# Hybrid block: forget-gated attention, SSD and linear recurrence with residual output

A Trainium2 kernel in Tile, and a series of changes to it. Each change is traced through the code, then its result is given.

The kernel normalises x, keeps it transposed as high and low F32R halves in `uh` and `ul`, and forms every input projection from three matmuls per 128-row slice of `w_in`. The projections feed convolutions, a chunked state-space scan (`ssd_unit`), a gated linear recurrence and causal attention with cumulative forget gates, and intermediate results pass through DRAM tiles. `sweep` is a generator that multiplies branch outputs by `w_out` in PSUM and adds the residual; its first pass is interleaved with attention by `fill`. Matmuls run on the tensor engine, transcendentals on the scalar engine, and elementwise work on the vector and GpSimd engines. Tile generates the semaphores and hands out the slots of each pool's tags, so reads, writes and slot reuse are ordered by tile dependencies.

## The inputs

The reference program's inputs, by name, type and shape:

~~~text
x: float32 [1, 2048, 1024]
norm_g: float32 [1, 1024]
w_in: float32 [1, 1024, 5656]
q_norm_g: float32 [1, 64]
k_norm_g: float32 [1, 64]
forget_b: float32 [1, 8]
ssd_conv_w: float32 [1, 4, 1536]
ssd_conv_b: float32 [1, 1536]
ssd_dt_bias: float32 [1, 16]
ssd_a_log: float32 [1, 16]
ssd_d: float32 [1, 16]
ssd_norm_g: float32 [1, 1024]
lru_conv_w: float32 [1, 4, 512]
lru_conv_b: float32 [1, 512]
lru_w_a: float32 [1, 8, 64, 64]
lru_b_a: float32 [1, 512]
lru_w_x: float32 [1, 8, 64, 64]
lru_b_x: float32 [1, 512]
lru_lambda: float32 [1, 512]
w_out: float32 [1, 2048, 1024]
~~~

## The kernel

This version passes the check below. Parts that the changes do not touch are left out, as marked.

~~~python
from contextlib import ExitStack
import concourse.bass as bass
import concourse.tile as tile
from concourse import mybir
from concourse.masks import make_identity
from concourse._compat import with_exitstack
F32 = mybir.dt.float32
F32R = mybir.dt.float32r
I32 = mybir.dt.int32
BF16 = mybir.dt.bfloat16
AF = mybir.ActivationFunctionType
ALU = mybir.AluOpType
AX = mybir.AxisListType
PSUM = bass.MemoryType.PSUM
DRAM = bass.MemoryType.DRAM
P = 128
S = 2048
D = 1024
NT = S // P
KD = D // P
EPS = 1e-6
C_Q, C_K, C_V, C_ZA, C_F, C_ZS, C_X, C_DT, C_XL, C_ZL = (
    0, 512, 1024, 1536, 2048, 2056, 3080, 4616, 4632, 5144)
NEG = -1.0e30
NSL = 9
NQ = 4
QB = 5
ZPOOL = True
LORD = "x0 x1 z0 g0 x2 z1 g1 x3 z2 z3 g2 g3"
LAG = 4
HP = 700
AHEAD = 1
NDV = 3
UP, DOWN = (0, 1, 2, 3, 4, 5, 6, 7), (7, 6, 5, 4, 3, 2, 1, 0)
ORD = (DOWN,) + (UP,) * 6 + (DOWN,)
XB = 8
GM = 1
PB = (2, 3, 2, 1)
@with_exitstack
def hybrid_block(ctx, tc, x, norm_g, w_in, q_norm_g, k_norm_g, forget_b, ssd_conv_w, ssd_conv_b,
# ... lines 41 to 43 left out
    def tpool(**kw):
        if kw.get("space") is not DRAM:
            kw["reuse_waits"] = "tile"
        return tc.tile_pool(**kw)
    V, A, G, T = nc.vector, nc.scalar, nc.gpsimd, nc.tensor
# ... lines 49 to 56 left out
    def dram(name, shape, dt=F32):
        return dp.tile(shape, dt, name=name, tag=name)
# ... lines 59 to 66 left out
    zs_d = [dram(f"zs_d{g}", [S, 512]) for g in range(2)]
    acs_d = dram("acs_d", [NT, 16, P])
    c_d = dram("c_d", [8, NT, P])
    gt_d = [dram(f"gt_d{g}", [4, P, S]) for g in range(2)]
    at_d = dram("at_d", [S, 512])
    lr_d = [dram(f"lr_d{m}", [P, S]) for m in range(4)]
    def ctile(name, shape, dt=F32):
        return cp.tile(shape, dt, name=name, tag=name)
    ident = ctile("ident", [P, P])
    make_identity(nc, ident)
    ones = ctile("ones", [P, P])
    V.memset(ones, 1.0)
    tri = ctile("tri", [P, P])
    G.affine_select(out=tri, in_=ones, pattern=[[1, P]], compare_op=ALU.is_ge, fill=0.0,
                    base=0, channel_multiplier=-1)
    drow = ctile("drow", [P, 16])
    G.dma_start(drow, ssd_d[0:1, :].partition_broadcast(P))
    NV = 102
    cv = ctile("cv", [P, NV])
    ngc = ctile("ngc", [P, 8])
    eps = ctile("eps", [P, 1])
    V.memset(eps, EPS)
    CV = {}
    dt = ctile("dt", [P, NT, 16])
    etot = ctile("etot", [P, NT, 16])
    rsn = ctile("rsn", [P, NT, 2])
    lsp = ctile("lsp", [P, 4])
    nlsp = ctile("nlsp", [P, 4])
    def rsqrt(pool, y, v, n, tag):
        i1 = pool.tile([P, n], I32, name=f"{tag}_i", tag="rs_i")
        t = pool.tile([P, n], F32, name=f"{tag}_t", tag="rs_t")
        V.tensor_scalar(i1, v.bitcast(I32), 1, None, op0=ALU.logical_shift_right)
        V.tensor_scalar(y.bitcast(I32), i1, -1.0, float(0x5F3759DF), op0=ALU.mult, op1=ALU.add)
        for _ in range(3):
            V.tensor_tensor(t, y, v, op=ALU.mult)
            V.scalar_tensor_tensor(t, t, -0.5, y, op0=ALU.mult, op1=ALU.mult)
            V.scalar_tensor_tensor(y, t, 1.5, y, op0=ALU.add, op1=ALU.mult)
    def rsqrt1(pool, y, v, scale, tag):
        t = pool.tile([P, 1], F32, name=f"{tag}_t", tag="rs_t1")
        h = pool.tile([P, 1], F32, name=f"{tag}_h", tag="rs_h1")
        A.activation(t, v, AF.Sqrt, scale=scale, bias=eps)
        V.tensor_scalar(h, v, 0.5 * scale, 0.5 * EPS, op0=ALU.mult, op1=ALU.add)
        V.reciprocal(y, t)
        V.scalar_tensor_tensor(t, y, h, y, op0=ALU.mult, op1=ALU.mult)
        V.scalar_tensor_tensor(y, t, -1.5, y, op0=ALU.add, op1=ALU.mult)
    def softplus(pool, y, xin, shape, tag):
        def tmp(nm):
            return pool.tile(shape, F32, name=f"{tag}_{nm}", tag=f"sp_{nm}")
# ... lines 115 to 137 left out
    psj = pb.enter_context(tpool(name="psj", bufs=3, space=PSUM))
    wrp = pb.enter_context(tpool(name="wrp", bufs=4))
    wp = pb.enter_context(tpool(name="wp", bufs=NSL))
    uh, ul = [], []
    for tb in range(4):
        uh.append([up.tile([P, 512], F32R, name=f"uh{tb}_{k}", tag=f"uh{tb}_{k}")
                   for k in range(KD)])
        ul.append([up.tile([P, 512], F32R, name=f"ul{tb}_{k}", tag=f"ul{tb}_{k}")
                   for k in range(KD)])
    gcount = [0]
    def weights(cols, rawp=wrp, eng=V):
        n = sum(w for _, w in cols)
        i = gcount[0]
        gcount[0] += 1
        wh, wl = [], []
        for k in range(KD):
            raw = rawp.tile([P, n], F32, name=f"wr{i}_{k}", tag="wr")
            h = wp.tile([P, n], F32R, name=f"wh{i}_{k}", tag="wh")
            l = wp.tile([P, n], F32R, name=f"wl{i}_{k}", tag="wl")
            o = 0
            for c, w in cols:
                dma(raw[:, o:o + w], w_in[k * P:(k + 1) * P, c:c + w])
                o += w
            A.copy(h, raw)
            eng.tensor_tensor(l, raw, h.bitcast(F32), op=ALU.subtract)
            wh.append(h)
            wl.append(l)
        return wh, wl, n
    rtx = ExitStack()
    rtp = rtx.enter_context(tpool(name="rtp", bufs=2, side="right"))
    with tpool(name="p0", bufs=2) as p0, tpool(name="p01", bufs=1) as p01, \
            tpool(name="px", bufs=XB) as px:
        xts = {}
        def load_x(t):
            xts[t] = px.tile([P, D], F32, name=f"xt{t}", tag="xt")
            dma(xts[t], xf[t * P:(t + 1) * P, :])
        ngr = p01.tile([8, P], F32, name="ngr")
        G.dma_start(ngr[0:8, :], norm_g[0].rearrange("(k p) -> k p", p=P))
        for t in range(4):
            load_x(t)
        wx0 = weights([(C_X, 256)])
        for t in range(4, 8):
            load_x(t)
        pr = psY.tile([P, P], F32, name="pr", tag="Y")
        T.transpose(pr[:, 0:8], ngr, ident[0:8, 0:8])
        V.tensor_copy(ngc, pr[:, 0:8])
        rows = p01.tile([P, P], F32, name="rows")
        V.memset(rows, 0.0)
        r = 0
        def put(name, src, n):
            nonlocal r
            dma(rows[r:r + n, :], src)
            CV[name] = r
            r += n
# ... lines 192 to 207 left out
        def c1(name, i=0):
            j = CV[name] + i
            return cv[:, j:j + 1]
        def norm_x(tb):
            ss = p0.tile([P, 4], F32, name=f"ss{tb}", tag="ss")
            rs = p0.tile([P, 4], F32, name=f"rs{tb}", tag="rs")
            for i in range(4):
                t = tb * 4 + i
                sq = p01.tile([P, D], BF16, name=f"sq{t}", tag="sq")
# ... lines 217 to 232 left out
        for tb in range(4):
            if tb + AHEAD < 4:
                norm_x(tb + AHEAD)
            for k in range(KD):
                pt, tag = ((psY, "Y"), (pst, "pt"))[(tb * KD + k) % 5 % 2]
                pt = pt.tile([P, 512], F32, name=f"pu{tb}_{k}", tag=tag)
# ... lines 239 to 245 left out
            if tb == 0:
                pr = psY.tile([P, P], F32, name="pr2", tag="Y")
# ... lines 248 to 257 left out
    def proj_tok(w, t, name):
        wh, wl, n = w
        ps = psj.tile([P, 512], F32, name=name, tag="pj")
        h, l, sl = uh[t // 4], ul[t // 4], slice(t % 4 * P, t % 4 * P + P)
        for k in range(KD):
            T.matmul(ps[:, 0:n], h[k][:, sl], wh[k], start=(k == 0), stop=False)
            T.matmul(ps[:, 0:n], h[k][:, sl], wl[k], start=False, stop=False)
            T.matmul(ps[:, 0:n], l[k][:, sl], wh[k], start=False, stop=(k == KD - 1))
        return ps
    def proj_tok2(w, t2, name, space=None):
        wh, wl, n = w
        pp, tag = space or (psj, "pj")
        ps = pp.tile([P, 2, 256], F32, name=name, tag=tag)
        for i in range(2):
            t = t2 * 2 + i
            h, l, sl = uh[t // 4], ul[t // 4], slice(t % 4 * P, t % 4 * P + P)
            for k in range(KD):
                T.matmul(ps[:, i, :], h[k][:, sl], wh[k], start=(k == 0), stop=False)
                T.matmul(ps[:, i, :], h[k][:, sl], wl[k], start=False, stop=False)
                T.matmul(ps[:, i, :], l[k][:, sl], wh[k], start=False, stop=(k == KD - 1))
        return ps
    def proj_ch(w, m, tb, name):
        wh, wl, n = w
        ps = psj.tile([P, 512], F32, name=name, tag="pj")
        ms = slice(m * P, m * P + P)
        for k in range(KD):
            T.matmul(ps, wh[k][:, ms], uh[tb][k], start=(k == 0), stop=False)
            T.matmul(ps, wh[k][:, ms], ul[tb][k], start=False, stop=False)
            T.matmul(ps, wl[k][:, ms], uh[tb][k], start=False, stop=(k == KD - 1))
        return ps
    def group_vz(pool, vpool, p):
        cols = [(C_V + p * P, P), (C_ZA + p * P, P)]
        if p == 0:
            cols += [(C_F, 8), (C_DT, 16)]
        w = weights(cols)
        for t2 in range(8):
            vs = vpool.tile([P, 2, 2, P], F32R, name=f"vs{p}_{t2}", tag="qk")
            zt = pool.tile([P, 2, P], F32, name=f"zt{p}_{t2}", tag="zt")
            if p == 0:
                pss = [proj_tok(w, t2 * 2 + i, f"pvz{p}_{t2 * 2 + i}")[:, 0:280].unsqueeze(1)
                       for i in range(2)]
            else:
                pss = [proj_tok2(w, t2, f"pvz{p}_{t2}")]
            m = 2 // len(pss)
            for j, ps in enumerate(pss):
                ii = slice(j * m, j * m + m)
                pv = ps[:, :, 0:P].rearrange("p i (h d) -> p i h d", d=64)
                A.activation(vs[:, ii, :, 0:64], pv, AF.Copy, scale=0.5)
                V.scalar_tensor_tensor(vs[:, ii, :, 64:128], pv, 0.5,
                                       vs[:, ii, :, 0:64].bitcast(F32), op0=ALU.mult,
                                       op1=ALU.subtract)
                th = (ap1 if p else pool).tile([P, m, P], F32, name=f"th{p}_{t2}_{j}",
                                               tag="sqq")
                A.activation(th, ps[:, :, P:2 * P], AF.Tanh, scale=0.5)
                V.scalar_tensor_tensor(zt[:, ii, :], th, 1.0, ps[:, :, P:2 * P], op0=ALU.add,
                                       op1=ALU.mult)
                if p == 0:
                    V.tensor_copy(etot[:, t2 * 2 + j, 0:8], ps[:, 0, 256:264])
                    V.tensor_copy(dt[:, t2 * 2 + j, :], ps[:, 0, 264:280])
            rr = slice(t2 * 256, t2 * 256 + 256)
            dma(v_d[p][rr].rearrange("(i p) h c -> p i (h c)", p=P),
                vs.bitcast(F32).rearrange("p i h c -> p i (h c)"))
            dma(za_d[p][rr, :].rearrange("(i p) c -> p i c", p=P), zt)
    def conv(pool, ps, prev, wname, bname, m, nm, ntile, acc, tag="", rtp=None):
        rt = (rtp or pool).tile([P, 515], F32, name=f"rt{nm}", tag="rt" + tag)
        A.copy(rt[:, 3:515], ps)
        if prev is None:
            G.memset(rt[:, 0:3], 0.0)
        else:
            G.tensor_copy(rt[:, 0:3], prev[:, 512:515])
        A.activation(acc, rt[:, 3:515], AF.Identity, scale=c1(wname, 3 * ntile + m),
# ... lines 329 to 335 left out
    with tpool(name="cvp", bufs=2) as pool, tpool(name="cl", bufs=1) as cl:
        for gq in range(6):
            if gq == 3:
                ll = cl.tile([P, 4], F32, name="ll")
# ... lines 340 to 343 left out
                V.tensor_scalar(nlsp, lsp, -1.0, None, op0=ALU.mult)
            w = weights([(C_X + gq * 256, 256)]) if gq else wx0
            prev = [None, None]
            for tb in range(4):
                for mm in range(2):
# ... lines 349 to 351 left out
                    acc = pool.tile([P, 512], F32, name=f"acc{nm}", tag="acc")
                    prev[mm] = conv(pool, ps, prev[mm], "cw", "cb", m, nm, 12, acc, str(mm), rtp)
                    th = pool.tile([P, 512], F32, name=f"thx{nm}", tag="thx")
                    A.activation(th, acc, AF.Tanh)
                    V.scalar_tensor_tensor(acc, th, 1.0, acc, op0=ALU.add, op1=ALU.mult)
                    ts = slice(tb * 512, tb * 512 + 512)
                    if m >= 8:
                        dma((bt_d if m < 10 else ct_d)[m % 2][:, ts], acc)
                    if m < 10:
                        pt = pst.tile([P, 4, P], F32, name=f"ptx{nm}", tag="pt")
                        for i in range(4):
                            T.transpose(pt[:, i, :], acc[:, i * P:(i + 1) * P], ident)
                        st = pool.tile([P, 4, P], F32, name=f"st{nm}", tag="stx")
                        A.copy(st, pt)
                        if m < 8:
                            dst = xs_d[m // 4][ts, (m % 4) * P:(m % 4 + 1) * P]
                        else:
                            dst = b_d[m - 8][ts, :]
                        dma(dst.rearrange("(i p) c -> p i c", p=P), st)
    rtx.close()
    sgx = ExitStack()
    sg = sgx.enter_context(tpool(name="sg", bufs=1, side="right"))
    nacs, eacs, dec = (sg.tile([P, NT, 16], F32, name=nm) for nm in ("nacs", "eacs", "dec"))
    def gates(g1):
        dtb = g1.tile([P, 16], F32, name="dtb")
        alg = g1.tile([P, 16], F32, name="alg")
        fgb = g1.tile([P, 8], F32, name="fgb")
# ... lines 379 to 381 left out
        xd = g1.tile([P, NT, 16], F32, name="xd")
        V.tensor_tensor(xd, dt, dtb.unsqueeze(1).broadcast_to([P, NT, 16]),
                        op=ALU.add)
        fx = g1.tile([P, NT, 8], F32, name="fx")
        V.tensor_tensor(fx, etot[:, :, 0:8], fgb.unsqueeze(1).broadcast_to([P, NT, 8]),
                        op=ALU.add)
        softplus(g1, dt.rearrange("p a b -> p (a b)"), xd.rearrange("p a b -> p (a b)"),
                 [P, 256], "spd")
        A.activation(alg, alg, AF.Exp)
        V.tensor_scalar(alg, alg, -1.0, None, op0=ALU.mult)
        adt2 = g1.tile([P, 256], F32, name="adt")
        adt = adt2.rearrange("p (a b) -> p a b", b=16)
        V.tensor_tensor(adt, dt, alg.unsqueeze(1).broadcast_to([P, NT, 16]), op=ALU.mult)
        acs2 = g1.tile([P, 256], F32, name="acs")
        pa = psY.tile([P, 512], F32, name="pacs", tag="Y")
        T.matmul(pa[:, 0:256], tri, adt2, start=True, stop=True)
        V.tensor_copy(acs2, pa[:, 0:256])
        V.tensor_scalar(nacs.rearrange("p a b -> p (a b)"), pa[:, 0:256], -1.0, None,
                        op0=ALU.mult)
        pa = psY.tile([P, 512], F32, name="ptot", tag="Y")
        T.matmul(pa[:, 0:256], ones, adt2, start=True, stop=True)
        A.activation(eacs.rearrange("p a b -> p (a b)"), acs2, AF.Exp)
        A.activation(etot.rearrange("p a b -> p (a b)"), pa[:, 0:256], AF.Exp)
        V.tensor_tensor(dec.rearrange("p a b -> p (a b)"), pa[:, 0:256], acs2,
                        op=ALU.subtract)
        A.activation(dec, dec, AF.Exp)
        V.tensor_tensor(dec, dec, dt, op=ALU.mult)
        ar = g1.tile([P, 2, P], F32, name="ar")
        for h in range(2):
            pq = psY.tile([P, 512], F32, name=f"par{h}", tag="Y")
# ... lines 412 to 416 left out
        lf = g1.tile([P, P], F32, name="lf")
        softplus(g1, lf, fx2, [P, P], "spf")
        V.tensor_scalar(lf, lf, -1.0, None, op0=ALU.mult)
        pc = psY.tile([P, 512], F32, name="pc", tag="Y")
        T.matmul(pc[:, 0:P], tri, lf, start=True, stop=True)
        cc = g1.tile([P, NT, 8], F32, name="cc")
        V.tensor_copy(cc.rearrange("p a b -> p (a b)"), pc[:, 0:P])
        pc = psY.tile([P, 512], F32, name="pc2", tag="Y")
        T.matmul(pc[:, 0:P], ones, lf, start=True, stop=True)
        tt = g1.tile([P, NT, 8], F32, name="tt")
        V.tensor_copy(tt.rearrange("p a b -> p (a b)"), pc[:, 0:P])
        for t in range(1, NT):
            V.tensor_tensor(cc[:, t, :], cc[:, t, :], tt[:, t - 1, :], op=ALU.add)
            if t < NT - 1:
                V.tensor_tensor(tt[:, t, :], tt[:, t, :], tt[:, t - 1, :], op=ALU.add)
        pq = psY.tile([P, 512], F32, name="pct", tag="Y")
        T.transpose(pq[:, 0:P], cc.rearrange("p a b -> p (a b)"), ident)
        cr = g1.tile([P, P], F32, name="cr")
        V.tensor_copy(cr, pq[:, 0:P])
        for t in range(NT):
            dma(c_d[:, t, :], cr[t * 8:(t + 1) * 8, :])
    group_vz(g0, g0, 0)
    g0x.close()
    with tpool(name="lxs", bufs=2) as lxs, tpool(name="lp1", bufs=1) as lp1, tpool(name="lp", bufs=2) as pool:
        wbd = {}
        HB = 1024
        for m in range(4):
            w = weights([(C_XL + m * P, P), (C_ZL + m * P, P)], eng=G)
            prev = [None]
            for nm, src in (("a", lru_w_a), ("x", lru_w_x)):
                wh = lp1.tile([P, P], F32R, name=f"bdh{nm}{m}", tag=f"bdh{nm}")
                wl = lp1.tile([P, P], F32R, name=f"bdl{nm}{m}", tag=f"bdl{nm}")
                wt = lp1.tile([P, P], F32, name=f"bd{nm}{m}", tag="bd")
# ... lines 450 to 457 left out
            def part(tb):
                return tb // 2, slice(tb % 2 * 512, tb % 2 * 512 + 512), f"l{m}_{tb}"
            def stage_x(tb):
                hb, sl, nm = part(tb)
                if tb % 2 == 0:
                    XC[hb] = pool.tile([P, HB], F32, name=f"XC{m}_{hb}", tag="XC")
                ps = proj_ch(w, 0, tb, f"pl{nm}")
                prev[0] = conv(pool, ps, prev[0], "lw", "lb", m, nm, 4, XC[hb][:, sl])
                xh = lxs.tile([P, 512], F32R, name=f"xh{nm}", tag="xh")
                xl = lxs.tile([P, 512], F32R, name=f"xl{nm}", tag="xl")
                A.copy(xh, XC[hb][:, sl])
                G.tensor_tensor(xl, XC[hb][:, sl], xh.bitcast(F32), op=ALU.subtract)
                xp[tb] = xh, xl
            def stage_z(tb):
                hb, sl, nm = part(tb)
                if tb % 2 == 0:
                    ZZ[hb] = lp1.tile([P, HB], F32, name=f"ZZ{m}_{hb}", tag="ZZ")
                pz = proj_ch(w, 1, tb, f"pz{nm}")
                t3 = pool.tile([P, 512], F32, name=f"tz{nm}", tag="t1")
# ... lines 477 to 484 left out
            def stage_g(tb):
                hb, sl, nm = part(tb)
                if tb % 2 == 0:
                    RA[hb] = pool.tile([P, HB], F32, name=f"RA{m}_{hb}", tag="RA")
                    MM[hb] = lp1.tile([P, HB], F32, name=f"MM{m}_{hb}", tag="MM")
                xc, ra, mm, zz = XC[hb], RA[hb], MM[hb], ZZ[hb]
                xh, xl = xp.pop(tb)
                def gate(k):
                    wh, wl = wbd[k, m]
                    pg = pst.tile([P, 512], F32, name=f"pg{k}{nm}", tag="pt")
                    T.matmul(pg, wh, xh, start=True, stop=False)
                    T.matmul(pg, wl, xh, start=False, stop=False)
                    T.matmul(pg, wh, xl, start=False, stop=True)
                    return pg
# ... lines 499 to 503 left out
                t1 = pool.tile([P, 512], F32, name=f"ti{nm}", tag="t1")
                A.activation(t1, pg, AF.Tanh, scale=0.5, bias=c1("bx", m))
                V.scalar_tensor_tensor(xc[:, sl], t1, 1.0, xc[:, sl], op0=ALU.add, op1=ALU.mult)
                t2 = pool.tile([P, 512], F32, name=f"tt{nm}", tag="t1")
# ... lines 508 to 519 left out
                hcol[0] = lp1.tile([P, 1], F32, name=f"hc{m}_{hb}", tag="hc")
# ... lines 521 to 525 left out
    with tpool(name="zp", bufs=2, side="right") as pool, tpool(name="g1", bufs=1, side="right") as g1:
        for gq in range(4):
            if gq == GM:
                gates(g1)
            w = weights([(C_ZS + gq * 256, 256)], eng=G if gq < 2 else V)
            for t2 in range(8):
                zt = pool.tile([P, 2, 256], F32, name=f"zs{gq}_{t2}", tag="zs")
                ps = proj_tok2(w, t2, f"pzs{gq}_{t2}", (pst, "pt") if t2 % 5 > 2 and gq == 0 else None)
                th = pool.tile([P, 2, 256], F32, name=f"thzs{gq}_{t2}", tag="thzs")
                A.activation(th, ps, AF.Tanh, scale=0.5)
                V.scalar_tensor_tensor(zt, th, 1.0, ps, op0=ALU.add, op1=ALU.mult)
                dst = zs_d[gq // 2][t2 * 256:(t2 + 1) * 256, (gq % 2) * 256:(gq % 2 + 1) * 256]
                dma(dst.rearrange("(i p) c -> p i c", p=P), zt)
    sx = ExitStack()
    s1 = sx.enter_context(tpool(name="s1", bufs=1, side="right"))
    s2 = sx.enter_context(tpool(name="s2", bufs=2, side="right"))
    state = [None, None]
    def ssd_unit(c, g):
        u = f"{c}_{g}"
        tsl = slice(c * P, (c + 1) * P)
        hs = slice(g * 8, g * 8 + 8)
        xs = s2.tile([P, 8, 64], F32, name=f"xs{u}", tag="xs")
        zz = s1.tile([P, 512], F32, name=f"zz{u}", tag="zz")
        bm = s2.tile([P, P], F32, name=f"bm{u}", tag="bm")
        bt = s2.tile([P, P], F32, name=f"bt{u}", tag="bt")
        ct = s2.tile([P, P], F32, name=f"ct{u}", tag="ct")
        dma(xs.rearrange("p h d -> p (h d)"), xs_d[g][tsl, :])
        dma(zz, zs_d[g][tsl, :])
        dma(bm, b_d[g][tsl, :])
        dma(bt, bt_d[g][:, tsl])
        dma(ct, ct_d[g][:, tsl])
        pc = psY.tile([P, 512], F32, name=f"cb{u}", tag="Y")
        T.matmul(pc[:, 0:P], bt, ct, start=True, stop=True)
        xd = s1.tile([P, 8, 64], F32, name=f"xd{u}", tag="xd")
        G.tensor_tensor(xd, xs, dt[:, c, hs].unsqueeze(2).broadcast_to([P, 8, 64]), op=ALU.mult)
        if c < NT - 1:
            xe = s1.tile([P, 8, 64], F32, name=f"xe{u}", tag="xe")
            G.tensor_tensor(xe, xs, dec[:, c, hs].unsqueeze(2).broadcast_to([P, 8, 64]),
                            op=ALU.mult)
        py = psY.tile([P, 512], F32, name=f"py{u}", tag="Y")
        for q in range(2):
            qs = slice(g * 8 + q * 4, g * 8 + q * 4 + 4)
            ab = s2.tile([P, 4, P], F32, name=f"ab{u}_{q}", tag="ab")
            dma(ab.rearrange("p h l -> p (h l)"),
                acs_d[c:c + 1, qs, :].rearrange("c h l -> c (h l)").partition_broadcast(P))
            G.affine_select(out=ab, in_=ab, pattern=[[0, 4], [1, P]], compare_op=ALU.is_ge,
                            fill=NEG, base=0, channel_multiplier=-1)
            for e in range(4):
                i = g * 8 + q * 4 + e
                A.activation(ab[:, e, :], ab[:, e, :], AF.Exp, bias=nacs[:, c, i:i + 1])
            V.tensor_tensor(ab, ab, pc[:, 0:P].unsqueeze(1).broadcast_to([P, 4, P]),
                            op=ALU.mult)
            for e in range(4):
                o = (q * 4 + e) * 64
                T.matmul(py[:, o:o + 64], ab[:, e, :], xd[:, q * 4 + e, :], start=True, stop=True)
        y = s2.tile([P, 8, 64], F32, name=f"y{u}", tag="y")
        y2 = y.rearrange("p h d -> p (h d)")
        G.tensor_tensor(xs, xs, drow[:, hs].unsqueeze(2).broadcast_to([P, 8, 64]), op=ALU.mult)
        V.tensor_tensor(y2, py, xs.rearrange("p h d -> p (h d)"), op=ALU.add)
        if state[g] is not None:
            po = psY.tile([P, 512], F32, name=f"po{u}", tag="Y")
            T.matmul(po, ct, state[g].rearrange("p h d -> p (h d)"), start=True, stop=True)
            yo = s1.tile([P, 8, 64], F32, name=f"yo{u}", tag="yo")
            V.tensor_tensor(yo, po.rearrange("p (h d) -> p h d", d=64),
                            eacs[:, c, hs].unsqueeze(2).broadcast_to([P, 8, 64]), op=ALU.mult)
            V.tensor_tensor(y, y, yo, op=ALU.add)
        V.tensor_tensor(y2, y2, zz, op=ALU.mult)
        sq = s1.tile([P, 512], F32, name=f"sqy{u}", tag="yo")
        A.activation(sq, y2, AF.Square, accum_out=rsn[:, c, g:g + 1])
        if c < NT - 1:
            pn = psY.tile([P, 512], F32, name=f"pn{u}", tag="Y")
            T.matmul(pn, bm, xe.rearrange("p h d -> p (h d)"), start=True, stop=True)
            if state[g] is None:
                st = s1.tile([P, 8, 64], F32, name=f"st{u}", tag=f"st{g}")
                V.tensor_copy(st.rearrange("p h d -> p (h d)"), pn)
            else:
                st = state[g]
                G.tensor_tensor(st, st, etot[:, c, hs].unsqueeze(2).broadcast_to([P, 8, 64]),
                                op=ALU.mult)
                V.tensor_tensor(st.rearrange("p h d -> p (h d)"), st.rearrange("p h d -> p (h d)"),
                                pn, op=ALU.add)
            state[g] = st
        def store():
            pt = psY.tile([P, 4, P], F32, name=f"pty{u}", tag="Y")
            for i in range(4):
                T.transpose(pt[:, i, :], y2[:, i * P:(i + 1) * P], ident)
            yt = s1.tile([P, 4, P], F32, name=f"yt{u}", tag="yt")
            A.copy(yt, pt)
            dma(gt_d[g][:, :, tsl].rearrange("i p t -> p i t"), yt)
# ... lines 615 to 625 left out
    rsv = s1.tile([P, NT * 2], F32, name="rsv")
# ... lines 627 to 635 left out
    def load_head(h):
        p, b = divmod(h, 2)
        hs = slice(b * 64, b * 64 + 64)
        pool = kvB if b else kvA
        kh = pool.tile([P, S], F32R, name=f"kh{h}", tag="kh")
        vv = pool.tile([P, NT, P], F32R, name=f"vv{h}", tag="vv")
        cb = pool.tile([P, S], F32, name=f"cb{h}", tag="cb")
        dma(cb, c_d[h:h + 1].rearrange("h t l -> h (t l)").partition_broadcast(P))
        dma(kh[0:64, :].bitcast(F32), qk_d["k", "h", p][hs, :])
        dma(kh[64:128, :].bitcast(F32), qk_d["k", "l", p][hs, :])
        dma(vv.bitcast(F32), v_d[p][:, b, :].rearrange("(t p) c -> p t c", p=P))
        heads[h] = [kh, vv, cb]
    def load_q(h, sb):
        p, b = divmod(h, 2)
        hs = slice(b * 64, b * 64 + 64)
        qh = kq.tile([P, 512], F32R, name=f"qh{h}_{sb}", tag="qh")
        ql = kq.tile([P, 512], F32R, name=f"ql{h}_{sb}", tag="ql")
        sb -= sb % 2
        qs = slice(sb * 256, sb * 256 + 512)
        for u in range(2):
            dma(qh[u * 64:u * 64 + 64, :].bitcast(F32), qk_d["q", "h", p][hs, qs])
            dma(ql[u * 64:u * 64 + 64, :].bitcast(F32), qk_d["q", "l", p][hs, qs])
        heads[h][3:] = [qh, ql]
    with tpool(name="ap", bufs=2) as pool, tpool(name="ap1", bufs=1) as ap1, \
            tpool(name="qkp", bufs=QB) as qkp:
        for p in range(4):
            w = weights([(C_Q + p * P, P), (C_K + p * P, P)])
            for th in range(8 // NQ):
                ss = pool.tile([P, NQ, 8], F32, name=f"sqk{p}_{th}", tag="sqk")
                rs = pool.tile([P, NQ, 8], F32, name=f"rqk{p}_{th}", tag="rqk")
                qks = []
                for i in range(NQ):
                    t2 = th * NQ + i
                    qk = qkp.tile([P, 2, 256], F32, name=f"qk{p}_{t2}", tag="qk")
# ... lines 670 to 672 left out
                    sq = ap1.tile([P, 2, 256], F32, name=f"sq{p}_{t2}", tag="sqq")
# ... lines 674 to 679 left out
                for i, qk in enumerate(qks):
# ... lines 681 to 684 left out
                    pt = pst.tile([P, 2, 256], F32, name=f"ptq{p}_{t2}", tag="pt")
# ... lines 686 to 690 left out
                    for j, (wn, gn) in enumerate((("q", "qg"), ("k", "kg"))):
                        sh = pool.tile([P, 256], F32R, name=f"sth{p}_{t2}_{j}", tag="sth")
                        sl = pool.tile([P, 256], F32R, name=f"stl{p}_{t2}_{j}", tag="stl")
# ... lines 694 to 716 left out
    def logits(h, sb):
        sm = a2.tile([P, 2], F32, name=f"sm{h}_{sb}", tag="sm")
        u = {"L": [], "sm": sm}
        steps = []
        def chunk(i, c0):
            kh, vv, cb, qh, ql = heads[h]
            u["vv"] = vv
            qt = sb * 2 + i
            n = (qt + 1) * P
            w = min(512, n - c0)
            if c0 == 0:
                u["L"].append(a4.tile([P, S], F32, name=f"L{h}_{qt}", tag="L"))
                u["mx"] = am.tile([P, 1], F32, name=f"mx{h}_{qt}", tag="mx")
            lt, mx = u["L"][i], u["mx"]
            last = c0 + w == n
            cc = cb[:, c0:c0 + w]
            if last:
                cm = a2.tile([P, 512], F32, name=f"cm{h}_{qt}", tag="cm")
                G.affine_select(out=cm[:, 0:w], in_=cc, pattern=[[-1, w]], compare_op=ALU.is_ge,
                                fill=-NEG, base=w - P, channel_multiplier=1)
                cc = cm[:, 0:w]
            qs = slice((sb % 2) * 256 + i * P, (sb % 2) * 256 + i * P + P)
            ps = psS.tile([P, 512], F32, name=f"S{h}_{qt}_{c0}", tag="S")
            T.matmul(ps[:, 0:w], qh[:, qs], kh[:, c0:c0 + w], start=True, stop=False)
            T.matmul(ps[:, 0:w], ql[:, qs], kh[:, c0:c0 + w], start=False, stop=True)
            V.tensor_tensor_reduce(lt[:, c0:c0 + w], ps[:, 0:w], cc, 1.0,
                                   -3.0e38 if c0 == 0 else mx, ALU.subtract, ALU.max, mx)
            if last:
                V.tensor_scalar(mx, mx, -1.0, None, op0=ALU.mult)
                A.activation(lt[:, 0:n], lt[:, 0:n], AF.Exp, bias=mx, accum_out=sm[:, i:i + 1])
        def first():
            j = units.index((h, sb))
            if j % 2 == 0 and j > 0:
                load_q(h, sb)
            za = a2.tile([P, 2, 64], F32, name=f"za{h}_{sb}", tag="za")
            u["za"] = za
            p, b = divmod(h, 2)
            dma(za, za_d[p][sb * 256:(sb + 1) * 256, b * 64:b * 64 + 64].rearrange(
                "(t p) c -> p t c", p=P))
            if j % 8 == 2 and h < 7:
                load_head(h + 1)
        steps.append(first)
        for i in range(2):
            for c0 in range(0, (sb * 2 + i + 1) * P, 512):
                steps.append(lambda i=i, c0=c0: chunk(i, c0))
        return u, steps
    def attend(h, sb, u, steps, fill):
        L, sm, vv, za = u["L"], u["sm"], u["vv"], u["za"]
        V.reciprocal(sm, sm)
        zg = a2.tile([P, 2, 64], F32, name=f"zg{h}_{sb}", tag="zg")
# ... lines 767 to 769 left out
        po = psO.tile([P, 256], F32, name=f"O{h}_{sb}", tag="O")
        nk = sb * 2 + 2
        def av(kp, ph, pl):
            for jj in range(2):
                kt = kp * 2 + jj
                ca = slice(P, 256) if kt == nk - 1 else slice(0, 256)
                T.matmul(po[:, ca], vv[:, kt, :], ph[:, jj, ca], start=(kt == 0), stop=False)
                T.matmul(po[:, ca], vv[:, kt, :], pl[:, jj, ca], start=False, stop=(kt == nk - 1))
        todo = None
        done = 0
        for kp in range(sb + 1):
            pt = psT.tile([P, 2, 256], F32, name=f"T{h}_{sb}_{kp}", tag="T")
# ... lines 782 to 790 left out
            ph = a3.tile([P, 2, 256], F32R, name=f"ph{h}_{sb}_{kp}", tag="ph")
            pl = a3.tile([P, 2, 256], F32R, name=f"pl{h}_{sb}_{kp}", tag="pl")
# ... lines 793 to 807 left out
        os_ = a2.tile([P, 256], F32, name=f"os{h}_{sb}", tag="os")
        A.copy(os_, po)
        pf = psO.tile([P, 256], F32, name=f"pf{h}_{sb}", tag="O")
        ats = a2.tile([P, 2, 64], F32, name=f"ats{h}_{sb}", tag="ats")
# ... lines 812 to 818 left out
    def load_wo(ks):
        w = {}
        for j, k in enumerate(ks):
            h = wo.tile([P, D], F32R, name=f"woh{k}", tag=f"woh{j}")
            l = wo.tile([P, D], F32R, name=f"wol{k}", tag=f"wol{j}")
            row = w_out[k * P:(k + 1) * P, :]
            if j < 7:
                whole = wo.tile([P, D], F32, name=f"wor{k}", tag=f"wol{j + 1}")
                dma(whole, row)
            for n in range(2):
# ... lines 829 to 831 left out
                else:
                    raw = o1.tile([P, 512], F32, name=f"wor{k}_{n}", tag=f"mt{n}")
# ... lines 834 to 839 left out
                else:
                    A.copy(h[:, cs], raw)
                    V.tensor_tensor(l[:, cs], raw, h[:, cs].bitcast(F32),
                                    op=ALU.subtract)
            w[k] = (h, l)
        return w
    def sweep(w, psP, psX, parts, resid, dst, ts):
        ks = [k0 + i for _, k0 in parts for i in range(4)]
        def mix(t):
            tsl = slice(t * P, (t + 1) * P)
            mh = o2.tile([P, 8, P], F32R, name=f"mh{t}_{ks[0]}", tag="mh")
            ml = o2.tile([P, 8, P], F32R, name=f"ml{t}_{ks[0]}", tag="ml")
            for j, (kind, k0) in enumerate(parts):
                sl = slice(j * 4, j * 4 + 4)
                mt = o1.tile([P, 4, P], F32, name=f"mt{t}_{k0}", tag=f"mt{j}")
                if kind == "att":
                    dma(mt.rearrange("p i c -> p (i c)"), at_d[tsl, :])
                    src = psX.tile([P, 4, P], F32, name=f"px{t}_{k0}", tag="X")
                    for i in range(4):
                        T.transpose(src[:, i, :], mt[:, i, :], ident)
                    A.copy(mh[:, sl, :], src)
                    V.tensor_tensor(ml[:, sl, :], src, mh[:, sl, :].bitcast(F32), op=ALU.subtract)
                    continue
                if kind == "lru":
                    for m in range(4):
                        dma(mt[:, m, :], lr_d[m][:, tsl])
                else:
                    dma(mt, gt_d[kind][:, :, tsl].rearrange("i p t -> p i t"))
                A.copy(mh[:, sl, :], mt)
                G.tensor_tensor(ml[:, sl, :], mt, mh[:, sl, :].bitcast(F32), op=ALU.subtract)
            return mh, ml
        cur = mix(ts[0])
        for i, t in enumerate(ts):
            nxt = mix(ts[i + 1]) if i + 1 < NT else None
            tsl = slice(t * P, (t + 1) * P)
            mh, ml = cur
            for n in range(4):
                cs = slice(n * 256, n * 256 + 256)
                if n % 2 == 0:
                    xr = o2.tile([P, 512], F32, name=f"xr{t}_{n}_{ks[0]}", tag="xr")
                    dma(xr, resid[tsl, n * 256:n * 256 + 512])
                xc = xr[:, n % 2 * 256:n % 2 * 256 + 256]
                ps = psP.tile([P, 2, 256], F32, name=f"po{t}_{n}_{ks[0]}", tag="P")
                for j, k in enumerate(ks):
                    yield
                    h, l = w[k]
                    o = ps[:, j // 4, :]
                    T.matmul(o, mh[:, j, :], h[:, cs], start=(j == 0), stop=False,
                             skip_group_check=True)
                    T.matmul(o, mh[:, j, :], l[:, cs], start=False, stop=False,
                             skip_group_check=True)
                    T.matmul(o, ml[:, j, :], h[:, cs], start=False, stop=(j % 4 == 3),
                             skip_group_check=True)
                for j, (kind, _) in enumerate(parts):
                    if kind in (0, 1):
                        V.scalar_tensor_tensor(xc, ps[:, j, :], rsn[:, t, kind:kind + 1], xc,
                                               op0=ALU.mult, op1=ALU.add)
                    else:
                        V.tensor_tensor(xc, xc, ps[:, j, :], op=ALU.add)
                if n % 2:
                    dma(dst[tsl, n * 256 - 256:n * 256 + 256], xr)
            cur = nxt
    with tc.high_priority(offset=HP):
        cur, steps = logits(*units[0])
        for st in steps:
            st()
    w = load_wo(range(8, 16))
    filler = sweep(w, psP, None, ((1, 8), ("lru", 12)), xf, pt_d, range(NT))
    count = [0, 0]
    recent = []
    def fill(ins):
        count[0] += 1
        recent.append(ins)
        want = count[0] * 512 // 288
        while want > count[1]:
            count[1] += 1
            with tc.issue_after(recent[max(0, len(recent) - 1 - LAG)].ins):
                next(filler, None)
    for i, (h, sb) in enumerate(units):
        nxt, steps = logits(*units[i + 1]) if i + 1 < len(units) else (None, [])
        attend(h, sb, cur, steps, fill)
        cur = nxt
    for _ in filler:
# ... lines 923 to 926 left out
    w = load_wo(list(range(4, 8)) + list(range(0, 4)))
    for _ in sweep(w, psP2, psX, ((0, 4), ("att", 0)), pt_d, of, range(NT - 1, -1, -1)):
        pass
    cx.close()
_INS = ['x', 'norm_g', 'w_in', 'q_norm_g', 'k_norm_g', 'forget_b', 'ssd_conv_w', 'ssd_conv_b',
        'ssd_dt_bias', 'ssd_a_log', 'ssd_d', 'ssd_norm_g', 'lru_conv_w', 'lru_conv_b', 'lru_w_a',
        'lru_b_a', 'lru_w_x', 'lru_b_x', 'lru_lambda', 'w_out']
_OUTS = [((1, 2048, 1024), 'float32')]
def kernel(**inputs):
    import numpy as _np
    import concourse.bacc as _bacc
    import concourse.tile as _tile
    from concourse import mybir as _mybir
    from concourse.bass_utils import run_bass_kernel_spmd as _run
    nc = _bacc.Bacc("TRN2", target_bir_lowering=False, num_devices=1)
    arrays, args = {}, []
    for name in _INS:
        a = _np.ascontiguousarray(inputs[name])
        arrays[f"in_{name}_dram"] = a
        args.append(nc.dram_tensor(f"in_{name}_dram", a.shape, _mybir.dt.from_np(a.dtype), kind="ExternalInput").ap())
    for i, (shape, dtype) in enumerate(_OUTS):
        dt = _mybir.dt.from_np(_np.dtype(dtype))
        args.append(nc.dram_tensor(f"out_{i}_dram", shape, dt, kind="ExternalOutput").ap())
    with _tile.TileContext(nc, schedule_with_timeline_sim=True) as tc:
# ... lines 951 to 955 left out
~~~

## The check

Each version is built for the chip and then run in the instruction-level simulator with its race detector on. The run must end, and the outputs must be finite and agree with the reference within bounds. A version can fail by a data race (a PSUM bank conflict among them), a semaphore race, a deadlock, NaN or inf, wrong values, a read of memory that it has not written, or a refusal by the build. The simulator fills memory that was never written with NaN and refuses most reads of bytes that still belong to an earlier tile. Tile gives a tile its slot at its first write; tiles of one tag take their slots in the order in which the code first writes them, while other ready work may be reordered; a deadlock over slots is found when the kernel is built.

## Change 1, to the kernel above

This one passes the check and is taken as given; a later change starts from it.

~~~diff
--- before.py
+++ after.py
@@ -22,7 +22,7 @@
 C_Q, C_K, C_V, C_ZA, C_F, C_ZS, C_X, C_DT, C_XL, C_ZL = (
     0, 512, 1024, 1536, 2048, 2056, 3080, 4616, 4632, 5144)
 NEG = -1.0e30
-NSL = 9
+NSL = 10
 NQ = 4
 QB = 5
 ZPOOL = True
@@ -87,8 +87,6 @@
     eps = ctile("eps", [P, 1])
     V.memset(eps, EPS)
     CV = {}
-    dt = ctile("dt", [P, NT, 16])
-    etot = ctile("etot", [P, NT, 16])
     rsn = ctile("rsn", [P, NT, 2])
     lsp = ctile("lsp", [P, 4])
     nlsp = ctile("nlsp", [P, 4])
@@ -145,7 +143,7 @@
         ul.append([up.tile([P, 512], F32R, name=f"ul{tb}_{k}", tag=f"ul{tb}_{k}")
                    for k in range(KD)])
     gcount = [0]
-    def weights(cols, rawp=wrp, eng=V):
+    def weights(cols, rawp=wrp, eng=V, wp=wp):
         n = sum(w for _, w in cols)
         i = gcount[0]
         gcount[0] += 1
@@ -289,7 +287,7 @@
         cols = [(C_V + p * P, P), (C_ZA + p * P, P)]
         if p == 0:
             cols += [(C_F, 8), (C_DT, 16)]
-        w = weights(cols)
+        w = weights(cols, *((gwr, V, gw) if p == 0 else ()))
         for t2 in range(8):
             vs = vpool.tile([P, 2, 2, P], F32R, name=f"vs{p}_{t2}", tag="qk")
             zt = pool.tile([P, 2, P], F32, name=f"zt{p}_{t2}", tag="zt")
@@ -371,7 +369,8 @@
     rtx.close()
     sgx = ExitStack()
     sg = sgx.enter_context(tpool(name="sg", bufs=1, side="right"))
-    nacs, eacs, dec = (sg.tile([P, NT, 16], F32, name=nm) for nm in ("nacs", "eacs", "dec"))
+    dt, nacs, eacs, dec, etot = (sg.tile([P, NT, 16], F32, name=nm)
+                                 for nm in ("dt", "nacs", "eacs", "dec", "etot"))
     def gates(g1):
         dtb = g1.tile([P, 16], F32, name="dtb")
         alg = g1.tile([P, 16], F32, name="alg")
@@ -435,7 +434,8 @@
         V.tensor_copy(cr, pq[:, 0:P])
         for t in range(NT):
             dma(c_d[:, t, :], cr[t * 8:(t + 1) * 8, :])
-    group_vz(g0, g0, 0)
+    with tpool(name="gwr", bufs=4) as gwr, tpool(name="gw", bufs=8) as gw:
+        group_vz(g0, g0, 0)
     g0x.close()
     with tpool(name="lxs", bufs=2) as lxs, tpool(name="lp1", bufs=1) as lp1, tpool(name="lp", bufs=2) as pool:
         wbd = {}
@@ -556,6 +556,8 @@
         dma(ct, ct_d[g][:, tsl])
         pc = psY.tile([P, 512], F32, name=f"cb{u}", tag="Y")
         T.matmul(pc[:, 0:P], bt, ct, start=True, stop=True)
+        cbm = s1.tile([P, P], F32, name=f"cbm{u}", tag="cbm")
+        V.tensor_tensor(cbm, pc[:, 0:P], tri, op=ALU.mult)
         xd = s1.tile([P, 8, 64], F32, name=f"xd{u}", tag="xd")
         G.tensor_tensor(xd, xs, dt[:, c, hs].unsqueeze(2).broadcast_to([P, 8, 64]), op=ALU.mult)
         if c < NT - 1:
@@ -573,8 +575,8 @@
             for e in range(4):
                 i = g * 8 + q * 4 + e
                 A.activation(ab[:, e, :], ab[:, e, :], AF.Exp, bias=nacs[:, c, i:i + 1])
-            V.tensor_tensor(ab, ab, pc[:, 0:P].unsqueeze(1).broadcast_to([P, 4, P]),
-                            op=ALU.mult)
+            V.scalar_tensor_tensor(ab, ab, 1.0, cbm.unsqueeze(1).broadcast_to([P, 4, P]),
+                                   op0=ALU.min, op1=ALU.mult)
             for e in range(4):
                 o = (q * 4 + e) * 64
                 T.matmul(py[:, o:o + 64], ab[:, e, :], xd[:, q * 4 + e, :], start=True, stop=True)
~~~

## Change 2, on top of change 1

~~~diff
--- before.py
+++ after.py
@@ -556,8 +556,6 @@
         dma(ct, ct_d[g][:, tsl])
         pc = psY.tile([P, 512], F32, name=f"cb{u}", tag="Y")
         T.matmul(pc[:, 0:P], bt, ct, start=True, stop=True)
-        cbm = s1.tile([P, P], F32, name=f"cbm{u}", tag="cbm")
-        V.tensor_tensor(cbm, pc[:, 0:P], tri, op=ALU.mult)
         xd = s1.tile([P, 8, 64], F32, name=f"xd{u}", tag="xd")
         G.tensor_tensor(xd, xs, dt[:, c, hs].unsqueeze(2).broadcast_to([P, 8, 64]), op=ALU.mult)
         if c < NT - 1:
@@ -575,8 +573,8 @@
             for e in range(4):
                 i = g * 8 + q * 4 + e
                 A.activation(ab[:, e, :], ab[:, e, :], AF.Exp, bias=nacs[:, c, i:i + 1])
-            V.scalar_tensor_tensor(ab, ab, 1.0, cbm.unsqueeze(1).broadcast_to([P, 4, P]),
-                                   op0=ALU.min, op1=ALU.mult)
+            V.tensor_tensor(ab, ab, pc[:, 0:P].unsqueeze(1).broadcast_to([P, 4, P]),
+                            op=ALU.mult)
             for e in range(4):
                 o = (q * 4 + e) * 64
                 T.matmul(py[:, o:o + 64], ab[:, e, :], xd[:, q * 4 + e, :], start=True, stop=True)
~~~

The change removes `cbm` from `ssd_unit` and multiplies `ab` directly by the broadcast `pc` in a plain `tensor_tensor`. Two things are to be checked: whether the `affine_select` with `NEG` alone makes every non-causal entry of `ab` zero after `Exp`, and whether `pc` keeps its `psY` slot until the second `q` pass has read it.

`G.affine_select` evaluates column minus partition, keeps entries at 0 or above, and writes -1e30 elsewhere. `Exp` then adds the finite bias `nacs[:, c, i:i + 1]`, which leaves about -1e30, far below the roughly -103 where fp32 exponentials vanish, so those entries become 0. `pc` is a finite product of `bt` and `ct`, so 0 times it stays 0. On the causal side `tri` was 1 and each exponent is a sum of non-positive steps, so neither the mask nor the clamp at 1.0 had changed anything there.

`pc` is read by two `V.tensor_tensor` multiplies, one per `q`. Between them stands the first write of `py`, the next tile of tag `Y`. Tile returns `pc`'s slot only after its last reader. The second multiply needs its own `ab`, the other of the two slots in `s2`, with its DMA, select and four `Exp` calls; none of these reads `py`. Even if `py` waited for `pc`'s slot, both multiplies could finish, so no circle closes and neither read sees another tile's bytes.

Verdict: it passes the check.

Result: the version passed the check.

## Change 3, on top of change 2

~~~diff
--- before.py
+++ after.py
@@ -556,6 +556,8 @@
         dma(ct, ct_d[g][:, tsl])
         pc = psY.tile([P, 512], F32, name=f"cb{u}", tag="Y")
         T.matmul(pc[:, 0:P], bt, ct, start=True, stop=True)
+        cbm = s1.tile([P, P], F32, name=f"cbm{u}", tag="cbm")
+        V.tensor_tensor(cbm, pc[:, 0:P], tri, op=ALU.mult)
         xd = s1.tile([P, 8, 64], F32, name=f"xd{u}", tag="xd")
         G.tensor_tensor(xd, xs, dt[:, c, hs].unsqueeze(2).broadcast_to([P, 8, 64]), op=ALU.mult)
         if c < NT - 1:
@@ -568,8 +570,6 @@
             ab = s2.tile([P, 4, P], F32, name=f"ab{u}_{q}", tag="ab")
             dma(ab.rearrange("p h l -> p (h l)"),
                 acs_d[c:c + 1, qs, :].rearrange("c h l -> c (h l)").partition_broadcast(P))
-            G.affine_select(out=ab, in_=ab, pattern=[[0, 4], [1, P]], compare_op=ALU.is_ge,
-                            fill=NEG, base=0, channel_multiplier=-1)
             for e in range(4):
                 i = g * 8 + q * 4 + e
                 A.activation(ab[:, e, :], ab[:, e, :], AF.Exp, bias=nacs[:, c, i:i + 1])
~~~

The change computes `cbm` from `pc` and `tri` in `ssd_unit`, removes the `affine_select` on `ab`, and keeps the multiply of `ab` by `pc`. Two things are to be checked: whether the entries of `ab` with column below partition are zero when the matmul into `py` reads them, and whether `Exp` over the whole of `ab` gives only finite values.

The removed `G.affine_select` stood between the DMA that fills `ab` and the `Exp`. The remaining multiply takes `pc[:, 0:P]`, which carries no mask; `cbm` is computed but is not its operand. Entries with column l below partition p therefore hold an exponential times `pc`, and the matmul into `py` would add later rows to earlier outputs. That place does not hold.

`Exp` meets the fault earlier. `ab` holds the cumulative sum at column l, and the bias `nacs` subtracts the one at partition p. Each step `adt` is `dt` times `-exp` of `alg`, which is negative. For l below p the difference is the positive sum of up to 127 step magnitudes, and no printed line bounds it. An average of 0.7 per row already carries 127 rows past 88.7, the end of fp32's exponential range.

With nothing replacing those arguments by `NEG`, the scalar engine writes infinities into the lower corner of `ab`. They appear before the multiply or the matmul of that `ab` runs, so this is met before the wrong sums are compared with the reference.

Verdict: it produces NaN or inf.

Result: the version produced NaN or inf.

~~~text
NonfiniteError: dt.float32@ab0_0_1_7530_set+256:[[512, 128], [1, 128]]_acted has 370 nonfinite elements, 2.25830078125%
~~~

## Change 4, to the kernel above

~~~diff
--- before.py
+++ after.py
@@ -556,6 +556,8 @@
         dma(ct, ct_d[g][:, tsl])
         pc = psY.tile([P, 512], F32, name=f"cb{u}", tag="Y")
         T.matmul(pc[:, 0:P], bt, ct, start=True, stop=True)
+        cbm = s1.tile([P, P], F32, name=f"cbm{u}", tag="cbm")
+        V.tensor_tensor(cbm, pc[:, 0:P], tri, op=ALU.mult)
         xd = s1.tile([P, 8, 64], F32, name=f"xd{u}", tag="xd")
         G.tensor_tensor(xd, xs, dt[:, c, hs].unsqueeze(2).broadcast_to([P, 8, 64]), op=ALU.mult)
         if c < NT - 1:
@@ -568,13 +570,11 @@
             ab = s2.tile([P, 4, P], F32, name=f"ab{u}_{q}", tag="ab")
             dma(ab.rearrange("p h l -> p (h l)"),
                 acs_d[c:c + 1, qs, :].rearrange("c h l -> c (h l)").partition_broadcast(P))
-            G.affine_select(out=ab, in_=ab, pattern=[[0, 4], [1, P]], compare_op=ALU.is_ge,
-                            fill=NEG, base=0, channel_multiplier=-1)
             for e in range(4):
                 i = g * 8 + q * 4 + e
                 A.activation(ab[:, e, :], ab[:, e, :], AF.Exp, bias=nacs[:, c, i:i + 1])
-            V.tensor_tensor(ab, ab, pc[:, 0:P].unsqueeze(1).broadcast_to([P, 4, P]),
-                            op=ALU.mult)
+            V.scalar_tensor_tensor(ab, ab, 1.0, cbm.unsqueeze(1).broadcast_to([P, 4, P]),
+                                   op0=ALU.min, op1=ALU.mult)
             for e in range(4):
                 o = (q * 4 + e) * 64
                 T.matmul(py[:, o:o + 64], ab[:, e, :], xd[:, q * 4 + e, :], start=True, stop=True)
~~~

The change removes the `affine_select` on `ab` and instead clamps the exponentials at 1.0 and multiplies them by `cbm`, a `tri`-masked copy of `pc`. Two things are to be checked: whether each non-causal entry of `ab` is exactly zero after the clamp and multiply, even where `Exp` overflows, and whether the clamp leaves every causal entry unchanged.

`tri` is 0 where column l is below partition p, so `cbm` is 0 there. `V.scalar_tensor_tensor` takes the minimum with 1.0 before multiplying, so even an infinite entry would become 1.0 and then 0. That arithmetic is right, but it starts only after `A.activation` has stored its result in `ab`.

With the select gone, `Exp` takes unmasked arguments in all 128 columns. For l below p its argument is the cumulative sum at l minus the one at p. Every `adt` is negative, being `dt` times `-exp` of `alg`, so this is a positive sum of up to 127 step magnitudes with no bound in the printed code. An average of 0.7 per row passes 88.7, where fp32 exponentials end. With steps of that size `Exp` leaves infinities in `ab`, and the check fails on that output before the clamp. What is broken is the simulator's rule on that output; the arithmetic of the clamp and the mask would still reach the zero.

On the causal side arguments are sums of non-positive steps, exponentials are at most 1, and the clamp changes nothing.

Verdict: it produces NaN or inf.

Result: the version produced NaN or inf.

~~~text
NonfiniteError: dt.float32@ab0_0_1_7522_set+256:[[512, 128], [1, 128]]_acted has 370 nonfinite elements, 2.25830078125%
~~~

## Change 5, to the kernel above

~~~diff
--- before.py
+++ after.py
@@ -873,31 +873,19 @@
             nxt = mix(ts[i + 1]) if i + 1 < NT else None
             tsl = slice(t * P, (t + 1) * P)
             mh, ml = cur
-            for n in range(4):
-                cs = slice(n * 256, n * 256 + 256)
-                if n % 2 == 0:
-                    xr = o2.tile([P, 512], F32, name=f"xr{t}_{n}_{ks[0]}", tag="xr")
-                    dma(xr, resid[tsl, n * 256:n * 256 + 512])
-                xc = xr[:, n % 2 * 256:n % 2 * 256 + 256]
-                ps = psP.tile([P, 2, 256], F32, name=f"po{t}_{n}_{ks[0]}", tag="P")
+            for n in range(2):
+                cs = slice(n * 512, n * 512 + 512)
+                xr = o2.tile([P, 512], F32, name=f"xr{t}_{n}_{ks[0]}", tag="xr")
+                dma(xr, resid[tsl, cs])
+                ps = psP.tile([P, 512], F32, name=f"po{t}_{n}_{ks[0]}", tag="P")
                 for j, k in enumerate(ks):
                     yield
                     h, l = w[k]
-                    o = ps[:, j // 4, :]
-                    T.matmul(o, mh[:, j, :], h[:, cs], start=(j == 0), stop=False,
-                             skip_group_check=True)
-                    T.matmul(o, mh[:, j, :], l[:, cs], start=False, stop=False,
-                             skip_group_check=True)
-                    T.matmul(o, ml[:, j, :], h[:, cs], start=False, stop=(j % 4 == 3),
-                             skip_group_check=True)
-                for j, (kind, _) in enumerate(parts):
-                    if kind in (0, 1):
-                        V.scalar_tensor_tensor(xc, ps[:, j, :], rsn[:, t, kind:kind + 1], xc,
-                                               op0=ALU.mult, op1=ALU.add)
-                    else:
-                        V.tensor_tensor(xc, xc, ps[:, j, :], op=ALU.add)
-                if n % 2:
-                    dma(dst[tsl, n * 256 - 256:n * 256 + 256], xr)
+                    T.matmul(ps, mh[:, j, :], h[:, cs], start=(j == 0), stop=False)
+                    T.matmul(ps, mh[:, j, :], l[:, cs], start=False, stop=False)
+                    T.matmul(ps, ml[:, j, :], h[:, cs], start=False, stop=(j == 7))
+                V.tensor_tensor(xr, xr, ps, op=ALU.add)
+                dma(dst[tsl, cs], xr)
             cur = nxt
     with tc.high_priority(offset=HP):
         cur, steps = logits(*units[0])
@@ -910,9 +898,9 @@
     def fill(ins):
         count[0] += 1
         recent.append(ins)
-        want = count[0] * 512 // 288
-        while want > count[1]:
-            count[1] += 1
+        want = count[0] * 256 // 288
+        if want > count[1]:
+            count[1] = want
             with tc.issue_after(recent[max(0, len(recent) - 1 - LAG)].ins):
                 next(filler, None)
     for i, (h, sb) in enumerate(units):
~~~

The change makes `sweep` accumulate all eight `ks` into one 512-column `ps`, add it to `xr` in a single `tensor_tensor`, and be advanced by a rewritten `fill`. Two things are to be checked: whether the `gt_d` part of each sum carries its `rsn` row factor before it reaches `xr`, and whether every step of `filler` is run before the second `load_wo`.

`store()` transposes `y2`, copies it with `A.copy(yt, pt)` and sends it to `gt_d`; no row factor is applied there. The `Square` activation gathers that same `y2`'s squares into `rsn`, one column per group. `mix` only splits the loaded `gt_d` tile into `mh` and `ml`. The removed `V.scalar_tensor_tensor` multiplied `ps[:, j, :]` by `rsn[:, t, kind:kind + 1]`, separately from the other half of `ps`.

Now four slices from `gt_d` and four from `"lru"` or `"att"` accumulate in the same 512 columns. `V.tensor_tensor(xr, xr, ps, op=ALU.add)` adds that sum with weight 1, and no per-row factor could now reach one part alone. Both sweeps contain such a part, kinds 1 and 0, so `of` receives the scan's contribution unnormalised: finite, but wrong.

The generator now yields 16 × 2 × 8 = 256 times. Since 256/288 is below 1, `want` grows by at most one per `fill` call, and each growth advances it once. `for _ in filler:` exhausts the remainder before the second `load_wo`, so that place holds.

Verdict: it gives wrong values.

Result: the version gave wrong values.

~~~text
output 0 (1, 2048, 1024): relative error 2.129e-01 (under 2e-2 is asked for); farthest at (0, 1279, 812): -9.039313316345215 for -0.3788074254989624
~~~
